# A change to a kernel

A Trainium2 kernel in raw Bass for eight cores. Each change is traced through the code before it is run; then its result is given, and at the end why.

## The inputs

From the reference program:

~~~python
D_MODEL = 1024
BATCH = 8
SEQ = 2048
DEPTH = 4
DEC_BATCH = 128
DEC_SEQ = 1
PAST_LEN = 16384
PAGE_SIZE = 128
CONV_WIDTH = D_MODEL // 2
CONV_HEADS = 8
CONV_K = 3
SSM_WIDTH = D_MODEL // 2
SSM_GROUP = 16
SSM_GROUPS = SSM_WIDTH // SSM_GROUP
SSM_STATE = 64
_FF_RAW = (8 * D_MODEL + 2) // 3
D_FF = ((_FF_RAW + 255) // 256) * 256
N_IN = 3 * CONV_WIDTH + SSM_WIDTH + 2 * D_MODEL
RMS_EPS = 1e-6
DT_MIN = 1e-3
DT_MAX = 1e-1
kernel_name = "gated_conv_s5_hybrid_step"
def setup_inputs(seed: int = 0) -> dict:
    key = jax.random.key(seed)
    ks = jax.random.split(key, 32)
    f32 = jnp.float32
    nrm = lambda k, s, sc: jax.random.normal(k, s, f32) * sc
    lam_im_base = jnp.pi * jnp.arange(SSM_STATE, dtype=f32)
    return {
        "x_prompt": nrm(ks[0], (BATCH, SEQ, D_MODEL), 1.0),
        "x_sample": nrm(ks[1], (DEC_BATCH, DEC_SEQ, D_MODEL), 1.0),
        "state_conv": nrm(ks[2], (DEPTH, DEC_BATCH, CONV_K - 1, CONV_WIDTH), 1.0),
        "state_ssm_re": nrm(ks[3], (DEPTH, DEC_BATCH, SSM_GROUPS, SSM_STATE), 0.5),
        "state_ssm_im": nrm(ks[4], (DEPTH, DEC_BATCH, SSM_GROUPS, SSM_STATE), 0.5),
        "norm1_g": 1.0 + nrm(ks[5], (DEPTH, D_MODEL), 0.02),
        "w_in": nrm(ks[6], (DEPTH, D_MODEL, N_IN), D_MODEL ** -0.5),
        "conv_w": nrm(ks[7], (DEPTH, CONV_K, CONV_WIDTH), CONV_K ** -0.5),
        "conv_b": nrm(ks[8], (DEPTH, CONV_WIDTH), 0.01),
        "ssm_lam_re": -0.5 + nrm(ks[9], (DEPTH, SSM_GROUPS, SSM_STATE), 0.01),
        "ssm_lam_im": lam_im_base + nrm(ks[10], (DEPTH, SSM_GROUPS, SSM_STATE), 0.01),
        "ssm_log_dt": jax.random.uniform(ks[11], (DEPTH, SSM_GROUPS), f32,
                                         math.log(DT_MIN), math.log(DT_MAX)),
        "ssm_b_re": nrm(ks[12], (DEPTH, SSM_GROUPS, SSM_STATE, SSM_GROUP), (2 * SSM_GROUP) ** -0.5),
        "ssm_b_im": nrm(ks[13], (DEPTH, SSM_GROUPS, SSM_STATE, SSM_GROUP), (2 * SSM_GROUP) ** -0.5),
        "ssm_c_re": nrm(ks[14], (DEPTH, SSM_GROUPS, SSM_GROUP, SSM_STATE), SSM_STATE ** -0.5),
        "ssm_c_im": nrm(ks[15], (DEPTH, SSM_GROUPS, SSM_GROUP, SSM_STATE), SSM_STATE ** -0.5),
        "ssm_d": nrm(ks[16], (DEPTH, SSM_WIDTH), 1.0),
        "w_glu": nrm(ks[17], (DEPTH, SSM_WIDTH, SSM_WIDTH), SSM_WIDTH ** -0.5),
        "b_glu": nrm(ks[18], (DEPTH, SSM_WIDTH), 0.01),
        "w_branch": nrm(ks[19], (DEPTH, CONV_WIDTH + SSM_WIDTH, D_MODEL), (D_MODEL // 2) ** -0.5),
        "w_out": nrm(ks[20], (DEPTH, D_MODEL, D_MODEL), (2 * DEPTH * D_MODEL) ** -0.5),
        "norm2_g": 1.0 + nrm(ks[21], (DEPTH, D_MODEL), 0.02),
        "w_gate_up": nrm(ks[22], (DEPTH, D_MODEL, 2 * D_FF), D_MODEL ** -0.5),
        "w_down": nrm(ks[23], (DEPTH, D_FF, D_MODEL), (2 * DEPTH * D_FF) ** -0.5),
        "final_g": 1.0 + nrm(ks[24], (D_MODEL,), 0.02),
    }
~~~

## The kernel

This version passes the check below. Parts that the changes do not touch are left out, as marked.

~~~python
import math
from contextlib import ExitStack
import numpy as np
import concourse.bass as bass
import concourse.mybir as mybir
from concourse.bass_utils import run_bass_kernel_spmd
F32 = mybir.dt.float32
BF16 = mybir.dt.bfloat16
ALU = mybir.AluOpType
AF = mybir.ActivationFunctionType
D = 1024
DEPTH = 4
NS = 16
# ... lines 14 to 62 left out
KINDS = ("proj", "ssm", "sum", "kfp", "par",
         "ut", "vcp", "acc", "ys", "gate", "sig", "silu", "sq", "rstd", "wbf", "bxb", "caf", "kfa", "sstb", "pex",
         "v", "cin", "tap", "ya", "h", "x", "utg", "m", "g", "hbf", "scan", "tw", "cm", "kfd", "fgx", "snew", "pv",
         "msk", "vs", "dd", "snc", "yb", "ysc")
# ... lines 67 to 76 left out
    def wait_ge(self, kind, *key):
        if self.counting:
            return
        v = self.counts.at[(kind,) + key]
        if self.seen.get(kind, 0) < v:
            self.seen[kind] = v
            self.eng.wait_ge(self.counts.sems[kind], v)
# ... lines 84 to 86 left out
    def wait_ge(self, sem, v):
        return self
# ... lines 89 to 112 left out
def build():
    nc = bass.Bass("TRN2", target_bir_lowering=False, dynamic_dma_scratch_size=4096)
    def din(name, shape):
        return nc.dram_tensor(name, list(shape), F32, kind="ExternalInput").ap()
    def dout(name, shape):
        return nc.dram_tensor(name, list(shape), F32, kind="ExternalOutput").ap()
    xp = din("xp", [2, 128, 8, 1024])
    xs = din("xs", [128, 8, NS])
    sst_in = din("sst", [DEPTH, 128, 2, 16, NS])
    scv_in = din("scv", [DEPTH, 128, 2, 4, NS])
    wseq = din("wseq", [DEPTH, 128, WLEN])
    pt_in = din("pt", [128, NPT])
    lam_in = din("lam", [128, 3, 64])
    bst_in = din("bst", [DEPTH, 128, 2, 256])
    bch_in = din("bch", [DEPTH, 4, 32, 512])
    c_in = din("cst", [DEPTH, 128, 2, 256])
    yp = dout("yp", [2, 128, 8, 1024])
    ysm = dout("ysm", [128, 8, NS])
    pconv_o = dout("pconv", [128, DEPTH, 2, 4])
    hc_o = dout("hc", [128, DEPTH, 2, 16])
    sconv_o = dout("sconv_o", [DEPTH, 128, 2, 4, NS])
    ssn_o = dout("ssn_o", [DEPTH, 128, 2, 16, NS])
    chd = nc.dram_tensor("chd", [5, DEPTH, 4, 2, 2, 4, 64], F32, kind="Internal").ap()
    kept = {"w": (8192, BF16), "c": (9216, BF16), "k": (4096, BF16), "t": (4096, F32)}
    kept = {z: nc.dram_tensor("kept_" + z, [DEPTH, 128, n], dt, kind="Internal").ap() for z, (n, dt) in kept.items()}
    es = ExitStack()
    def sb(name, shape, dt=F32):
        return es.enter_context(nc.sbuf_tensor(name, list(shape), dt))
    X = sb("X", [128, 8, NCOL])
    H = sb("H", [128, 8, NCOL], BF16)
    R = sb("R", [128, 16, NCOL], BF16)
    RING = sb("RING", [128, NSLOT, 2048], BF16)
    SCR = sb("SCR", [128, NSCR, 520])
    CIN0 = sb("CIN", [128, 256 + NCOL])
    TW = sb("TW", [128, 2, 16, 128])
    GS = sb("GS", [128, 2, 4, 128])
    HB2 = sb("HBF", [128, 2, 1032], BF16)
    HBF = HB2[:].rearrange("p h (r q k) -> p h r q k", r=2, q=4)
    V = sb("V", [128, 16, 2, 128], BF16)
    VS = sb("VS", [128, 16, NS], BF16)
    WBF = sb("WBF", [128, 2, 2, 16, 128], BF16)
    CAF = sb("CAF", [128, 2, 16, 9, 32], BF16)
    KF = sb("KF", [128, 16, 256], BF16)
    BXB = sb("BXB", [128, 2, 16, 32], BF16)
    PRS = sb("PRS", [128, 5, 512])
    AB = sb("AB", [128, 7, 64])
    HC = sb("HC", [128, DEPTH, 2, 16])
    CONVST = sb("CONVST", [128, DEPTH, 2, 4])
    PT = sb("PT", [128, NPT])
    IDF = sb("IDF", [128, 128])
    ID32 = sb("ID32", [128, 32])
    ONESB = sb("ONESB", [128, 128], BF16)
    MG2 = sb("MG2", [128, 2])
    EPSC = sb("EPSC", [128, 3])
    SST = sb("SST", [128, 2, 16, NS])
    SSTB = sb("SSTB", [128, 2, 16, NS], BF16)
    SNEW = sb("SNEW", [128, 2, 16, NS])
    SCV = sb("SCV", [128, 2, 4, NS])
    CINS = sb("CINS", [128, 4, NS])
    PS = es.enter_context(nc.psum_tensor("ps", [128, 8, 512], F32))
    CH = R[:, 0:2, :].rearrange("p a b -> p (a b)").bitcast(F32)[:, 0:640].rearrange("p (z c) -> p z c", z=10)
    TP = WBF[0:64].rearrange("p a b q c -> p (a b q c)").bitcast(F32)[:, 0:1280].rearrange("p (z c) -> p z c", z=10)
    CIN1 = R[:, 12:16, :].rearrange("p a b -> p (a b)").bitcast(F32)[:, 0:256 + NCOL]
    CINB = (CIN0[:], CIN1)
    CINF = R[:, 12:16, :].rearrange("p a b -> p (a b)").bitcast(F32)[:, 0:2048]
    VF = V[:].rearrange("p q h k -> p (q h k)").bitcast(F32).rearrange("p (f x) -> p f x", f=4)
    HF = [HB2[:, hb, :].bitcast(F32)[:, 0:512] for hb in range(2)]
    PW = (CIN0[:, 0:512], CIN0[:, 512:1024], CINF[:, 0:512], CINF[:, 512:1024])
    PA = (HF[0], HF[1], CINF[:, 1024:1536], CINF[:, 1536:2048])
    def rf32(a, b, n):
        return R[:, a:b, :].rearrange("p a b -> p (a b)").bitcast(F32)[:, 0:n]
    def table_inputs(it):
# ... lines 185 to 191 stand in the diff
                 + [f"{k}{z}" for k in ("keep", "back") for z in "wckt"]
                 + [f"{k}{f}" for k in ("pbt", "pw", "pa4") for f in range(4)])
    sems = {k: es.enter_context(nc.semaphore(f"s_{k}")) for k in KINDS}
    sems.update({k: es.enter_context(nc.semaphore(f"d_{k}")) for k in dma_kinds})
    counts = Counts(sems)
    mark = counts.mark
    state = {"counting": True}
    BANK = {}
    SLOT = {}
    UNIT_END = {}
    def bc(ap, dims, off=0):
        return bass.AP(ap.tensor, ap.offset + off, [list(ap.ap[0])] + [list(x) for x in dims])
    def pcol(name, idx):
        r = PTB[name] + idx
        return PT[:, r:r + 1]
    def half_of(it):
        return it // DEPTH, it % DEPTH
    def blocks(it):
        return BLOCKS[it // DEPTH]
    def has_s(it):
        return it // DEPTH == SAMPLE_HALF
    def x_loaded(W, half, b, c0, n, kt):
        W.wait_ge(f"lx{b}{kt // 4}", half)
        if c0 + n > 1024:
            W.wait_ge("lxs", half)
    WBG = WBF[:].rearrange("p a b q c -> p (a b q c)").bitcast(F32)
    def gate_at(it, j, b, n):
        if it // DEPTH == 0:
            i = (2 * j + b) % 8
            if i < 4:
                return [("wbg", 2 * i + g, WBG[:, 1024 * i + 512 * g:1024 * i + 512 * g + n]) for g in range(2)]
            i -= 4
        else:
            i = (3 * j + b) % 9
            if i < 5:
                return [("wbg", 2 * i + g, WBG[:, 768 * i + 384 * g:768 * i + 384 * g + n]) for g in range(2)]
            i -= 5
        return [("scr", 2 * i + g, SCR[:, 2 * i + g, 0:n]) for g in range(2)]
    def kf_bank(it, r):
        return 7 if it else 4 + r % 4
    def wide(i, c0, n):
        return bc(SCR[:, i, 0:1], [[1, n]], c0)
    TWF = TW[:].rearrange("p r q k -> p (r q k)")
    def sig_at(it, b, mo, n):
        k = 4 * b + mo if it // DEPTH == 0 else (4 * b + mo) % 10
        w = 512 if it // DEPTH == 0 else 384
        return k, TWF[:, w * k:w * k + n]
    def x_before(it, which, kt, b):
        if which == "n2":
            return ("x", it, "wo", kt, b)
        if which == "n1" and it % DEPTH == 0:
            return None
        return ("x", it - 1 if which == "n1" else it, "fd1", kt, b)
    TAILJ = (4, 5, 6, 7)
    def tensor(e):
        W = Waits(e, counts, state["counting"])
        rel = {}
        st = {"u": 0, "banks": list(range(8)), "i": 0}
        def take(b):
            if b in rel:
                W.wait_ge(*rel[b])
            return b
        def ring():
            st["i"] = (st["i"] + 1) % len(st["banks"])
            return take(st["banks"][st["i"]])
        def unit(tag):
            i = st["u"]
            ui = i % NU
            assert UNITS[ui][0] == tag, (tag, UNITS[ui])
            st["u"] = i + 1
            slot = i % NSLOT
            W.wait_ge(f"w{slot}", i)
# ... lines 264 to 297 left out
        def kf_taps(it, r):
            bk = take(kf_bank(it, r))
            W.wait_ge("caf", it, 7, 1)
# ... lines 301 to 309 left out
            rel[bk] = ("kfd", it, r)
        H8 = [(k, k) for k in range(8)]
        def state_in(it, f):
            for bk in (0, 1):
                take(bk)
            if it < DEPTH:
                for hs in range(2):
                    W.wait_ge("wbf", it, 3, hs, 1)
# ... lines 318 to 330 left out
        def state_out(it, f):
# ... lines 332 to 334 left out
            if it < DEPTH:
                W.wait_ge("kfd", it, 7)
# ... lines 337 to 344 left out
            if it < DEPTH:
                W.wait_ge("caf", it, 8, 1)
# ... lines 347 to 558 left out
        def parameters():
            for z in range(10):
# ... lines 561 to 563 left out
                W.wait_ge("pv", "z")
                ins = e.matmul(PS[0:64, bk, 128 * (z % 4):128 * (z % 4) + 128], lhsT=CH[:, z, :], rhs=IDF[:], start=True, stop=True)
                rel[bk] = ("pv", "tp")
            ins.then_inc(*mark("par"))
        W.wait_ge("msk", "aff")
# ... lines 569 to 573 left out
        for it in range(NIT):
# ... lines 575 to 588 left out
    def scalar(e):
        W = Waits(e, counts, state["counting"])
# ... lines 591 to 599 left out
        def norm(it, which, n_id, b, c0, n):
            W.wait_ge("msk", "id")
# ... lines 602 to 623 left out
        def inputs(it):
            if it:
                W.wait_ge("keepw", it - 1)
            for f in range(4):
                for hs in (1, 0):
                    for g2 in range(2):
                        yield ("cm", it, "w", f, hs)
                        W.wait_ge("cm", it, "w", f, hs)
                        src = table_inputs(it)[0 if hs else 1][f]
                        act(WBF[:, hs, :, 4 * f:4 * f + 4, 64 * g2:64 * g2 + 64], src.rearrange("p (z q x) -> p z q x", z=2, q=4), AF.Copy,
                            scale=MG2[:, g2:g2 + 1]).then_inc(*mark("wbf", it, f, hs, g2))
        def outputs_begin(it):
            if it:
                W.wait_ge("keepc", it - 1)
            for g2 in range(2):
                h = slice(64 * g2, 64 * g2 + 64)
                yield ("cm", it, "bx")
                W.wait_ge("cm", it, "bx")
                act(BXB[h, :, :, 16 * g2:16 * g2 + 16], PQ[1][h], AF.Copy).then_inc(*mark("bxb", it, g2))
            yield from outputs(it, 0, 0)
        def outputs(it, m0, m1):
            for m in range(m0, m1 + 1):
                src = STC if m == 0 else PQ[1 + m % 2]
                for g2 in range(2):
                    h = slice(64 * g2, 64 * g2 + 64)
                    yield ("cm", it, "c", m)
                    W.wait_ge("cm", it, "c", m)
                    act(CAF[h, :, :, m, 16 * g2:16 * g2 + 16], src[h], AF.Copy).then_inc(*mark("caf", it, m, g2))
        def tables(it):
            yield from inputs(it)
            yield from outputs_begin(it)
            yield from outputs(it, 1, 8)
        def run(g):
            for _ in g:
                pass
        def kf_taps(it, r):
            if it:
                W.wait_ge("keepk", it - 1)
            W.wait_ge("kfp", it, r)
            act(KF[:, 2 * r:2 * r + 2, 128:256], PS[:, kf_bank(it, r), :].rearrange("p (q c) -> p q c", q=2)[:, :, 128:256], AF.Copy).then_inc(*mark("kfa", it, r, 3))
            for s4 in range(3):
                h = slice(32 * s4, 32 * s4 + 32)
                act(KF[h, 2 * r:2 * r + 2, 32 * s4 + 32:128], PS[h, kf_bank(it, r), :].rearrange("p (q c) -> p q c", q=2)[:, :, 32 * s4 + 32:128],
                    AF.Copy).then_inc(*mark("kfa", it, r, s4))
        def mixer(it):
            half, l = half_of(it)
            blks = blocks(it)
            nb = len(blks)
            if has_s(it):
                W.wait_ge("sst", l)
                act(SSTB[:], SST[:], AF.Copy).then_inc(*mark("sstb", it))
            def v_copy(f, b, c0, n):
                if b == 0:
                    slot(2 * (f % 2), ("cin", it, f, nb - 1), it, "v", f)
                    slot(2 * (f % 2) + 1, ("cin", it, f, nb - 1), it, "v+", f)
                W.wait_ge("proj", it, "v", f, b)
                act(wide(2 * (f % 2), c0, n), PS[:, BANK[it, "v", f, b], 0:n], AF.Copy).then_inc(*mark("vcp", it, f, b))
            def u_copy(f):
                if it:
                    W.wait_ge("ssm", it - 1, 3, "y", 1)
                for i in range(2):
                    W.wait_ge("proj", it, "u", f, i)
                    q = 4 * f + 2 * i
                    act(V[:, q:q + 2, :, :].rearrange("p q h k -> p (q h k)"), PS[:, BANK[it, "u", f, i], :], AF.Copy).then_inc(*mark("ut", it, f, i))
                if has_s(it):
                    W.wait_ge("proj", it, "us", f)
                    if it % DEPTH:
                        W.wait_ge("ssm", it - 1, "sy")
                    for rg in range(4):
                        act(VS[96:128, 4 * f + rg, :], PS[32 * rg:32 * rg + 32, BANK[it, "us", f], 0:NS], AF.Copy).then_inc(*mark("vs", it, f, rg))
            def taps_begin(f):
                i = 4 + 2 * (f % 2)
                slot(i, ("ya", it, f, nb - 1), it, "acc", f)
                slot(i + 1, ("ya", it, f, nb - 1), it, "acc+", f)
                ncol = 1040 if has_s(it) else 1024
                for b in range(nb):
                    W.wait_ge("cin", it, f, b)
                act(wide(i, 0, ncol), CINB[f % 2][:, 256:256 + ncol], AF.Identity, scale=pcol("cw", l * 12 + 8 + f),
                    bias=pcol("cb", l * 4 + f)).then_inc(*mark("acc", it, f))
            def gelu(f):
                if f > 1:
                    for bi in range(2):
                        W.wait_ge("ssm", it, f, "y", bi)
                        act(R[:, UT + f, 512 * bi:512 * bi + 512], PS[:, 2 + bi, :], AF.Gelu).then_inc(*mark("yb", it, f, bi))
                    return
                for rg in range(4):
                    W.wait_ge("ssm", it, f, "y", rg // 2)
                    for s4 in range(4):
                        src = PS[32 * s4:32 * s4 + 32, 2 + rg // 2, 256 * (rg % 2):256 * (rg % 2) + 256].rearrange("p (h k) -> p h k", h=2)
                        dst = bc(R[32 * rg:32 * rg + 32, YS + f, 128 * s4:128 * s4 + 1], [[512, 2], [1, 128]])
                        act(dst, src, AF.Gelu).then_inc(*mark("ys", it, f, rg, s4))
            def gate(j, b, c0, n):
                if j == 0:
                    W.wait_ge("ssm", it, 3, "b")
                    if it < DEPTH:
                        W.wait_ge("keepw", it)
                for (name, (kind, i, at), g) in zip(("ga", "gs"), gate_at(it, j, b, n), range(2)):
                    slot((kind, i) if kind == "wbg" else i, ("m", it, j, b), it, name, j, b)
                    W.wait_ge("proj", it, name, j, b)
                    act(at, PS[:, BANK[it, name, j, b], 0:n], AF.Sigmoid).then_inc(*mark("gate", it, j, b, g))
            for b, (c0, n) in enumerate(blks):
                v_copy(0, b, c0, n)
                v_copy(1, b, c0, n)
# ... lines 727 to 733 stand in the diff
                v_copy(2, b, c0, n)
            taps_begin(2)
            for b, (c0, n) in enumerate(blks):
                v_copy(3, b, c0, n)
            if it:
                gelu(0)
            taps_begin(3)
# ... lines 741 to 751 stand in the diff
                W.wait_ge("ssm", it, "sb")
                if l:
                    W.wait_ge("ssn", it - 1)
                act(SNEW[:].rearrange("p r q t -> p (r q t)"), PS[:, BANK[it, "sb"], :], AF.Copy).then_inc(*mark("snc", it))
                W.wait_ge("ssm", it, "sy")
                for rg in range(4):
                    act(R[32 * rg:32 * rg + 32, YS:YS + 4, 1024:1024 + NS],
                        PS[96:128, BANK[it, "sy"], 0:16 * NS].rearrange("p (f r t) -> p r f t", f=4, r=4)[:, rg], AF.Gelu).then_inc(*mark("ys", it, "s", rg))
            ahead = [(j, b) for j in range(8) for b in range(nb)][:8 if nb == 2 else 9]
            for i, (j, b) in enumerate(ahead):
                gate(j, b, *blks[b])
                if i == nb - 1:
                    gelu(2)
                if i == 2 * nb - 1:
                    gelu(3)
            W.wait_ge("scan", it, 3, "end")
            if it < DEPTH:
                W.wait_ge("keept", it)
            for b, (c0, n) in enumerate(blks):
                for mo in range(4):
                    k, at = sig_at(it, b, mo, n)
                    slot(("tw", k), ("utg", it, b, mo), it, "sig", b, mo)
                    W.wait_ge("proj", it, "glu", b, mo)
                    act(at, PS[:, BANK[it, "glu", b, mo], 0:n], AF.Sigmoid, bias=pcol("bg", l * 4 + mo), scale=1.0).then_inc(*mark("sig", it, b, mo))
            for j, b in [(j, b) for j in range(8) for b in range(nb)][len(ahead):]:
                gate(j, b, *blks[b])
        def ffn(it):
            blks = blocks(it)
            nb = len(blks)
            st = {"k": 0, "step": 0}
            g = tables(it + 1) if it + 1 < DEPTH else None
            nxt = next(g) if g is not None else None
            def step():
                nonlocal nxt
                st["step"] += 1
                for _ in range(2):
                    if nxt is not None and STEP.get(nxt, 999) < st["step"] - 1:
                        nxt = next(g, None)
            def silu(t, b, c0, n):
                i = slot(st["k"] % 5 + 3, ("g", it, t, b), it, "silu", t, b)
                st["k"] += 1
                W.wait_ge("proj", it, "g", t, b)
                act(SCR[:, i, 0:n], PS[:, BANK[it, "g", t, b], 0:n], AF.Silu).then_inc(*mark("silu", it, t, b))
            for pi, (t0, nt) in enumerate(FFN_PASSES):
                k0 = 0
                if pi == 0:
                    for b, (c0, n) in enumerate(blks):
                        for t in range(2):
                            silu(t, b, c0, n)
                    for b, (c0, n) in enumerate(blks):
                        silu(2, b, c0, n)
                    k0 = 3
                for t in range(t0 + k0, t0 + nt):
                    for b, (c0, n) in enumerate(blks):
                        silu(t, b, c0, n)
                        step()
                if pi == 1:
                    while nxt is not None:
                        nxt = next(g, None)
                for j in range(8 if pi == 0 else 4):
                    for b in range(nb):
                        if pi == 0:
                            step()
                        elif nb * j + b < 8 and it + 1 < DEPTH:
                            kf_taps(it + 1, nb * j + b)
        def parameters():
            v = PRS[:].rearrange("p a b -> p (a b)")
            def col(z):
                return v[:, 64 * z:64 * z + 64]
            W.wait_ge("msk", "id")
            W.wait_ge("pv", "in")
            act(col(3), col(2), AF.Exp).then_inc(*mark("pex", "dt"))
            W.wait_ge("pv", "th")
# ... lines 825 to 831 left out
        for it in range(NIT):
# ... lines 833 to 845 left out
    def vector(e):
        W = Waits(e, counts, state["counting"])
# ... lines 848 to 857 left out
        def norm(it, which, n_id, b, c0, n, kts=range(8)):
# ... lines 859 to 885 left out
            e.tensor_copy(TW[:, 0, :, 0:1], AB[:, 4, q0:q0 + 16].rearrange("p (q o) -> p q o", o=1)).then_inc(*own())
            yield
            e.tensor_copy(TW[:, 1, :, 0:1], AB[:, 5, q0:q0 + 16].rearrange("p (q o) -> p q o", o=1)).then_inc(*own())
            done()
            n_ = 1
            tb = PRS[:].rearrange("p a b -> p (a b)")
            while n_ < 128:
                z1 = tb[:, 0:16 * n_].rearrange("p (q k) -> p q k", q=16)
                z2 = tb[:, 1024:1024 + 16 * n_].rearrange("p (q k) -> p q k", q=16)
                ar_, ai_ = TW[:, 0, :, 0:n_], TW[:, 1, :, 0:n_]
                br_ = bc(TW[:, 0, :, n_ - 1:n_], [[128, 16], [0, n_]])
                bi_ = bc(TW[:, 1, :, n_ - 1:n_], [[128, 16], [0, n_]])
                yield
                tt(z1, ar_, br_, ALU.mult).then_inc(*own())
                yield
                tt(z2, ai_, bi_, ALU.mult).then_inc(*own())
                yield
                done()
                tt(TW[:, 0, :, n_:2 * n_], z1, z2, ALU.subtract).then_inc(*own())
                done()
                yield
                tt(z1, ar_, bi_, ALU.mult).then_inc(*own())
                yield
                tt(z2, ai_, br_, ALU.mult).then_inc(*own())
                yield
                done()
                tt(TW[:, 1, :, n_:2 * n_], z1, z2, ALU.add).then_inc(*(own() if n_ < 64 else mark("tw", it)))
                done()
                if n_ == 64:
                    W.wait_ge("tw", it)
                n_ *= 2
            yield
        def cmul(it, out, s, mr, mi, *name):
            P, Q = PQ[3], PQ[4]
            yield
            tt(P, s, mr, ALU.mult).then_inc(*own())
            yield
            tt(Q, bass.AP(s.tensor, s.offset + 256, [list(s.ap[0]), [-256, 2], [1, 256]]), mi, ALU.mult).then_inc(*own())
            yield
            done()
            tt(out[:, 0, :], P[:, 0, :], Q[:, 0, :], ALU.subtract).then_inc(*own())
            yield
            tt(out[:, 1, :], P[:, 1, :], Q[:, 1, :], ALU.add).then_inc(*mark("cm", it, *name))
            STEP["cm", it, *name] = st["step"]
            W.wait_ge("cm", it, *name)
        def inputs(it):
            for f in range(4):
                B_, P_, A_ = (t[f] for t in table_inputs(it))
                pb, pw = (t.rearrange("p (z x) -> p z x", z=2) for t in (B_, P_))
                W.wait_ge(f"pbt{f}", it)
                W.wait_ge(f"pw{f}", it)
                yield from cmul(it, pb, pb, bc(P_, [[0, 2], [1, 256]]), bc(P_, [[0, 2], [1, 256]], 256), "w", f, 1)
                W.wait_ge(f"pa4{f}", it)
                yield from cmul(it, pw, pb, bc(A_, [[0, 2], [1, 256]]), bc(A_, [[0, 2], [1, 256]], 256), "w", f, 0)
        def v4(t):
            return t.rearrange("p z (q c) -> p z q c", q=16)
        def cmul_s(it, out, s, zr, zi, conj, *name):
            P, Q = PQ[3], PQ[4]
            q0 = 16 * (it % DEPTH)
            def cmr(z):
                return bc(AB[:, z, q0:q0 + 16], [[0, 2], [1, 16], [0, 16]])
            yield
            tt(v4(P), v4(s), cmr(zr), ALU.mult).then_inc(*own())
            yield
            sw = bass.AP(s.tensor, s.offset + 256, [list(s.ap[0]), [-256, 2], [16, 16], [1, 16]])
            tt(v4(Q), sw, cmr(zi), ALU.mult).then_inc(*own())
            yield
            done()
            tt(out[:, 0, :], P[:, 0, :], Q[:, 0, :], ALU.add if conj else ALU.subtract).then_inc(*own())
            yield
            tt(out[:, 1, :], P[:, 1, :], Q[:, 1, :], ALU.subtract if conj else ALU.add).then_inc(*mark("cm", it, *name))
            STEP["cm", it, *name] = st["step"]
# ... lines 958 to 971 stand in the diff
                    W.wait_ge("bxb", it, 1)
                if m > 2:
                    W.wait_ge("caf", it, m - 2, 1)
                yield from cmul_s(it, PQ[1 + m % 2], STC if m == 1 else PQ[1 + (m - 1) % 2], 0, 1, True, "c", m)
        def skips(it):
            yield
            done()
            r0 = PTB["d"] + 16 * (it % DEPTH)
            tt(PRS[:, 3, :].rearrange("p (q c) -> p q c", q=16), bc(ID32[:, 0:1], [[0, 16], [1, 32]]), bc(PT[:, r0:r0 + 1], [[1, 16], [0, 32]]),
               ALU.mult).then_inc(*mark("dd", it))
        def tables(it):
            yield from turns(it)
            yield from inputs(it)
            yield from outputs_begin(it)
            yield from outputs(it, 1, 8)
            yield from skips(it)
        def run(g):
            for _ in g:
                pass
        def kf_skip(it, r):
            W.wait_ge("dd", it)
            W.wait_ge("kfa", it, r, 2)
            for s4 in range(4):
                h = slice(32 * s4, 32 * s4 + 32)
                m = mark("kfd", it, r) if s4 == 3 else own()
                tt(KF[h, 2 * r:2 * r + 2, 32 * s4:32 * s4 + 32], PS[h, kf_bank(it, r), :].rearrange("p (q c) -> p q c", q=2)[:, :, 32 * s4:32 * s4 + 32],
                   PRS[h, 3, :].rearrange("p (q c) -> p q c", q=16)[:, 2 * r:2 * r + 2, :], ALU.add).then_inc(*m)
        def mixer(it):
            half, l = half_of(it)
            blks = blocks(it)
            nb = len(blks)
            sample = has_s(it)
            def cin(f):
                for b, (c0, n) in enumerate(blks):
                    cin1(f, b, c0, n)
            def cin1(f, b, c0, n):
                W.wait_ge("proj", it, "c", f, b)
                W.wait_ge("vcp", it, f, b)
                if f > 1 or it:
                    before = (it, f - 2) if f > 1 else (it - 1, f + 2)
                    W.wait_ge("acc", *before)
                    W.wait_ge("tap", *before)
                tt(CINB[f % 2][:, 256 + c0:256 + c0 + n], PS[:, BANK[it, "c", f, b], 0:n], wide(2 * (f % 2), c0, n), ALU.mult).then_inc(*mark("cin", it, f, b))
            def taps(f):
                CB = CINB[f % 2]
                w0, w1 = pcol("cw", l * 12 + f), pcol("cw", l * 12 + 4 + f)
                acc = wide(4 + 2 * (f % 2), 0, NCOL)
                def row(a):
                    return CB[:, 128 * a:128 * a + 256].rearrange("p (r k) -> p r k", r=2)
                W.wait_ge("cin", it, f, nb - 1)
                e.tensor_copy(row(0)[:, :, 1:128], row(8)[:, :, 0:127]).then_inc(*own())
                e.tensor_copy(row(0)[:, :, 0:1], CONVST[:, l, :, f:f + 1]).then_inc(*own())
                done()
                e.tensor_copy(CONVST[:, l, :, f:f + 1], row(8)[:, :, 127:128]).then_inc(*own())
                W.wait_ge("acc", it, f)
                stt(acc[:, 0:1024], CB[:, 128:1152], w1, acc[:, 0:1024], ALU.mult, ALU.add).then_inc(*own())
                done()
                if sample:
                    sa = acc[:, 1024:1040]
                    if f == 0 and it % DEPTH:
                        W.wait_ge("scs1", it - 1)
                    e.tensor_copy(CINS[:, f, :], CB[:, 1280:1296]).then_inc(*mark("tap", it, f, "s"))
                    W.wait_ge("scv", l)
                    stt(sa, SCV[:, 1, f, :], w1, sa, ALU.mult, ALU.add).then_inc(*own())
                    done()
                    stt(sa, SCV[:, 0, f, :], w0, sa, ALU.mult, ALU.add).then_inc(*own())
                stt(acc[:, 0:1024], CB[:, 0:1024], w0, acc[:, 0:1024], ALU.mult, ALU.add).then_inc(*mark("tap", it, f))
            def ya(f):
                acc = wide(4 + 2 * (f % 2), 0, NCOL)
                done()
                W.wait_ge("tap", it, f)
                for b, (c0, n) in enumerate(blks):
                    W.wait_ge("proj", it, "zb", f, b)
                    tt(R[:, YA + f, c0:c0 + n], acc[:, c0:c0 + n], PS[:, BANK[it, "zb", f, b], 0:n], ALU.mult).then_inc(*mark("ya", it, f, b))
            def scan(f):
# ... lines 1047 to 1060 left out
                if f == 0:
                    if it < DEPTH:
                        W.wait_ge("kfd", it, 7)
                else:
                    W.wait_ge("scan", it, f - 1, "end")
                tt(v1, psg, Cb, ALU.mult).then_inc(*mark("scan", it, f, "v1"))
                tt(v2, psx, Sb, ALU.mult).then_inc(*mark("scan", it, f, "v2"))
                W.wait_ge("scan", it, f, "v2")
                tt(GS[:, 0], v1[:, 0], v2[:, 0], ALU.add).then_inc(*mark("scan", it, f, "g0"))
                tt(GS[:, 1], v1[:, 1], v2[:, 1], ALU.subtract).then_inc(*mark("scan", it, f, "g1"))
            def scan_rest(f):
                hb = f % 2
                qs = slice(4 * f, 4 * f + 4)
                if f > 1:
                    W.wait_ge("ssm", it, f - 2, "y", 1)
                e.tensor_copy(HBF[:, hb, :, :, 0:1], HC[:, l, :, qs].rearrange("p r (q o) -> p r q o", o=1)).then_inc(*own())
                W.wait_ge("scan", it, f, "g1")
                for ri in range(2):
                    for q in range(4):
                        e.tensor_tensor_scan(
                            out=GS[:, ri, q, :], data0=bc(AB[:, 6, 16 * l + 4 * f + q:16 * l + 4 * f + q + 1], [[0, 128]]), data1=GS[:, ri, q, :],
                            initial=HC[:, l, ri, 4 * f + q:4 * f + q + 1], op0=ALU.mult, op1=ALU.add).then_inc(*own())
            def scan_end(f):
                hb = f % 2
                qs = slice(4 * f, 4 * f + 4)
                v1 = PRS[:, 0:2, :].rearrange("p r (q k) -> p r q k", q=4)
                v2 = PRS[:, 2:4, :].rearrange("p r (q k) -> p r q k", q=4)
                Cb = bc(TW[:, 0, qs, :], [[0, 2], [128, 4], [1, 128]])
                Sb = bc(TW[:, 1, qs, :], [[0, 2], [128, 4], [1, 128]])
                g0 = GS[:, 0, 0, 0:1]
                gx = bass.AP(g0.tensor, g0.offset + 512, [list(g0.ap[0]), [-512, 2], [128, 4], [1, 128]])
                done()
                tt(v1, GS[:, :, :, :], Cb, ALU.mult).then_inc(*own())
                tt(v2, gx, Sb, ALU.mult).then_inc(*own())
                done()
                tt(HBF[:, hb, 0, :, 1:129], v1[:, 0], v2[:, 0], ALU.subtract).then_inc(*mark("hbf", it, f, 0))
                tt(HBF[:, hb, 1, :, 1:129], v1[:, 1], v2[:, 1], ALU.add).then_inc(*mark("hbf", it, f, 1))
                def o1(t):
                    return t[:, :, 127]
                tt(HC[:, l, 0, qs], o1(v1[:, 0]), o1(v2[:, 0]), ALU.subtract).then_inc(*own())
                tt(HC[:, l, 1, qs], o1(v1[:, 1]), o1(v2[:, 1]), ALU.add).then_inc(*mark("scan", it, f, "end"))
            def gather(f):
                W.wait_ge("yb", it, f, 1)
                for rg in range(4):
                    for s4 in range(4):
                        src = R[32 * s4:32 * s4 + 32, UT + f, 256 * rg:256 * rg + 256].rearrange("p (h k) -> p h k", h=2)
                        dst = bc(R[32 * rg:32 * rg + 32, YS + f, 128 * s4:128 * s4 + 1], [[512, 2], [1, 128]])
                        e.tensor_copy(dst, src).then_inc(*mark("ysc", it, f, 4 * rg + s4))
            def sample_ssm():
                ar = bc(AB[:, 0, 16 * l:16 * l + 16], [[1, 16], [0, NS]])
                ai = bc(AB[:, 1, 16 * l:16 * l + 16], [[1, 16], [0, NS]])
                t1 = PRS[:, 0, 0:256].rearrange("p (q t) -> p q t", t=NS)
                t2 = PRS[:, 0, 256:512].rearrange("p (q t) -> p q t", t=NS)
                W.wait_ge("sst", l)
                W.wait_ge("scan", it, 3, "end")
                W.wait_ge("snc", it)
                for ri in range(2):
                    tt(t1, SST[:, ri], ar, ALU.mult).then_inc(*own())
                    tt(t2, SST[:, 1 - ri], ai, ALU.mult).then_inc(*own())
                    done()
                    tt(SNEW[:, ri], SNEW[:, ri], t1, ALU.add).then_inc(*own())
                    done()
                    tt(SNEW[:, ri], SNEW[:, ri], t2, ALU.subtract if ri == 0 else ALU.add).then_inc(*(mark("snew", it) if ri else own()))
                    if ri == 0:
                        done()
            def merge(j, b, c0, n):
                (_, _, ga), (_, _, gs) = gate_at(it, j, b, n)
                W.wait_ge("gate", it, j, b, 1)
                W.wait_ge("proj", it, "oa", j, b)
                tt(ga, ga, PS[:, BANK[it, "oa", j, b], 0:n], ALU.mult).then_inc(*mark("m", it, j, b, "a"))
                W.wait_ge("proj", it, "ob", j, b)
                tt(gs, gs, PS[:, BANK[it, "ob", j, b], 0:n], ALU.mult).then_inc(*mark("m", it, j, b, "b"))
                W.wait_ge("m", it, j, b, "b")
                tt(R[:, MT[j], c0:c0 + n], ga, gs, ALU.add).then_inc(*mark("m", it, j, b))
            for b, (c0, n) in enumerate(blks):
                cin1(0, b, c0, n)
                cin1(1, b, c0, n)
# ... lines 1138 to 1158 stand in the diff
                    scan_end(f)
            else:
                taps(1)
                scan(0)
                scan_rest(0)
                ya(0)
                scan_end(0)
                ya(1)
                scan(1)
                scan_rest(1)
                cin(2)
                taps(2)
                scan_end(1)
                cin(3)
                scan(2)
                scan_rest(2)
                taps(3)
                ya(2)
                ya(3)
                scan_end(2)
                scan(3)
                scan_rest(3)
                scan_end(3)
            gather(2)
            gather(3)
            if sample:
                sample_ssm()
            for b, (c0, n) in enumerate(blks):
                for mo in range(4):
                    W.wait_ge(*(("ys", it, mo, 3, 3) if mo < 2 else ("ysc", it, mo, 15)))
                    if c0 + n > 1024:
                        W.wait_ge("ys", it, "s", 3)
                    W.wait_ge("sig", it, b, mo)
                    tt(R[:, UT + mo, c0:c0 + n], R[:, YS + mo, c0:c0 + n], sig_at(it, b, mo, n)[1], ALU.mult).then_inc(*mark("utg", it, b, mo))
            for j in range(8):
                for b, (c0, n) in enumerate(blks):
                    merge(j, b, c0, n)
        def tail(it, what, which, n_it, n_id):
            blks = blocks(it)
            nb = len(blks)
            for b, (c0, n) in enumerate(blks):
                for j in TAILJ[:2]:
                    add_x(it, what, j, b, c0, n)
                if b == 0:
                    for j in TAILJ[2:]:
                        add_x(it, what, j, b, c0, n)
                else:
                    pc0, pn = blks[b - 1]
                    norm(n_it, which, n_id, b - 1, pc0, pn, range(0, 2))
                    add_x(it, what, TAILJ[2], b, c0, n)
                    norm(n_it, which, n_id, b - 1, pc0, pn, range(2, 4))
                    add_x(it, what, TAILJ[3], b, c0, n)
                    norm(n_it, which, n_id, b - 1, pc0, pn, range(4, 8))
            if which != "n2":
                norm(n_it, which, n_id, nb - 1, *blks[nb - 1])
        def ffn(it):
            blks = blocks(it)
            nb = len(blks)
            st["step"] = 0
            g = tables(it + 1) if it + 1 < DEPTH else None
            def step(n):
                st["step"] += 1
                if g is not None:
                    for _ in range(n):
                        next(g, None)
            def glu(t, t0, b, c0, n):
                i = SLOT[it, "silu", t, b]
                W.wait_ge("silu", it, t, b)
                W.wait_ge("proj", it, "up", t, b)
                tt(R[:, t - t0, c0:c0 + n], SCR[:, i, 0:n], PS[:, BANK[it, "up", t, b], 0:n], ALU.mult).then_inc(*mark("g", it, t, b))
            for pi, (t0, nt) in enumerate(FFN_PASSES):
                k0 = 0
# ... lines 1231 to 1253 left out
        def parameters():
# ... lines 1255 to 1263 left out
            e.tensor_copy(v[:, 0:192], AB[:, 4:7, :].rearrange("p a b -> p (a b)")).then_inc(*mark("pv", "in"))
            W.wait_ge("pv", "in")
            W.wait_ge("pex", "dt")
            tt(a, lr, dt, ALU.mult).then_inc(*own())
            tt(th, li, dt, ALU.mult).then_inc(*mark("pv", "th"))
# ... lines 1269 to 1319 left out
            e.tensor_copy(col(19), CH[:, 9, :]).then_inc(*mark("pv", "z"))
# ... lines 1321 to 1324 left out
            e.tensor_copy(TP[:, 8:10, :], PS[0:64, 7, 0:256].rearrange("p (z c) -> p z c", z=2)).then_inc(*mark("pv", "tp"))
# ... lines 1326 to 1328 left out
        W.wait_ge("msk")
        e.tensor_reduce(out=MG2[:], in_=IDF[:].rearrange("p (r g c) -> p g r c", r=4, g=2), axis=mybir.AxisListType.XY, op=ALU.add).then_inc(*own())
        e.tensor_reduce(out=ID32[:], in_=IDF[:].rearrange("p (r c) -> p c r", r=4), axis=mybir.AxisListType.X, op=ALU.add).then_inc(*mark("pv", "mg"))
        norm(0, "n1", 0, 1, *blocks(0)[1])
        for it in range(NIT):
# ... lines 1334 to 1349 left out
    def gpsimd(e):
        W = Waits(e, counts, state["counting"])
# ... lines 1352 to 1359 left out
        e.memset(IDF[:], 0.0).then_inc(*mark("msk", "id"))
        W.wait_ge("msk", "id")
        e.affine_select(out=IDF[:], in_=IDF[:], pattern=[[-1, 128]], compare_op=ALU.not_equal, fill=1.0, base=0, channel_multiplier=1).then_inc(*mark("msk", "aff"))
# ... lines 1363 to 1369 left out
        e.memset(KF[:], 0.0).then_inc(*mark("msk"))
# ... lines 1371 to 1373 left out
    def sync(e):
        W = Waits(e, counts, state["counting"])
# ... lines 1376 to 1408 left out
        def keep(it):
            W.wait_ge("tw", it)
            e.dma_start(out=kept["t"][it], in_=tiles["t"]).then_inc(*mark("keept", it, by=16))
            W.wait_ge("wbf", it, 3, 0, 1)
            e.dma_start(out=kept["w"][it], in_=tiles["w"]).then_inc(*mark("keepw", it, by=16))
            W.wait_ge("caf", it, 8, 1)
            e.dma_start(out=kept["c"][it], in_=tiles["c"]).then_inc(*mark("keepc", it, by=16))
            W.wait_ge("kfa", it, 7, 2)
            W.wait_ge("kfd", it, 7)
# ... lines 1418 to 1435 left out
        def sample_in(it):
# ... lines 1437 to 1442 left out
            e.dma_start(out=SST[:], in_=sst_in[l]).then_inc(*mark("sst", l, by=16))
# ... lines 1444 to 1446 left out
        def sample_out(it):
# ... lines 1448 to 1451 left out
            e.dma_start(out=ssn_o[l], in_=SNEW[:]).then_inc(*mark("ssn", it, by=16))
# ... lines 1453 to 1456 left out
        W.wait_ge("pv", "tp")
# ... lines 1458 to 1464 left out
        for it in range(NIT):
# ... lines 1466 to 1569 left out
~~~

## The check

Each version is built for the chip and then run in the instruction-level simulator with its race detector on. The run must end, and the outputs must be finite and agree with the reference within bounds. A version can fail by a data race, a semaphore race, a deadlock, NaN or inf, wrong values, a read of memory that it has not written, or a refusal by the build. The simulator fills memory that was never written with NaN and refuses most reads of bytes that still belong to an earlier tile.

## Change 1, to the kernel above

~~~diff
--- before.py
+++ after.py
@@ -185,7 +185,7 @@
         if it:
             return [VF[:, f, :] for f in range(4)], PW, PA
         return ([rf32(4, 8, 2048)[:, 512 * f:512 * f + 512] for f in range(4)], [rf32(8, 12, 2048)[:, 512 * f:512 * f + 512] for f in range(4)],
-                (HF[0], HF[1], rf32(2, 3, 512), rf32(3, 4, 512)))
+                (HF[0], HF[1], SST[:].rearrange("p r q t -> p (r q t)"), SNEW[:].rearrange("p r q t -> p (r q t)")))
     dma_kinds = ([f"w{i}" for i in range(NSLOT)] + [f"lx{b}{k}" for b in range(3) for k in range(2)]
                  + ["lxs", "lam", "pt", "bst", "cst", "sst", "scv",
                     "chd", "yst", "ystb", "scs0", "scs1", "ssn", "out"]
@@ -727,7 +727,14 @@
             taps_begin(0)
             u_copy(0)
             taps_begin(1)
+            if it == 0:
+                W.wait_ge("msk")
+                W.wait_ge("pv", "mg")
+                run(outputs_begin(0))
+                run(outputs(0, 1, 1))
             u_copy(1)
+            if it == 0:
+                run(outputs(0, 2, 8))
             u_copy(2)
             u_copy(3)
             for b, (c0, n) in enumerate(blks):
@@ -741,11 +748,9 @@
             if it:
                 gelu(1)
             else:
-                W.wait_ge("msk")
-                W.wait_ge("pv", "mg")
-                run(tables(0))
                 for r in range(8):
                     kf_taps(0, r)
+                run(inputs(0))
                 gelu(0)
                 gelu(1)
             if has_s(it):
@@ -958,14 +963,12 @@
             W.wait_ge("cm", it, *name)
         def outputs_begin(it):
             W.wait_ge("bst", it)
-            W.wait_ge("wbf", it, 2, 0, 1)
             yield from cmul_s(it, PQ[1], STB, 2, 3, False, "bx")
             yield
             W.wait_ge("cst", it)
             e.tensor_scalar(out=STC[:, 1, :], in0=STC[:, 1, :], scalar1=-1.0, scalar2=None, op0=ALU.mult, op1=ALU.bypass).then_inc(*mark("cm", it, "c", 0))
             STEP["cm", it, "c", 0] = st["step"]
             W.wait_ge("cm", it, "c", 0)
-            W.wait_ge("wbf", it, 3, 0, 1)
         def outputs(it, m0, m1):
             for m in range(m0, m1 + 1):
                 if m == 2:
@@ -1138,21 +1141,23 @@
             taps(0)
             if it == 0:
                 taps(1)
+                run(outputs_begin(0))
+                run(outputs(0, 1, 8))
                 ya(0)
                 ya(1)
+                W.wait_ge("caf", 0, 8, 1)
                 run(turns(0))
                 cin(2)
                 taps(2)
                 cin(3)
                 taps(3)
-                run(inputs(0))
                 ya(2)
                 ya(3)
-                run(outputs_begin(0))
-                run(outputs(0, 1, 8))
                 run(skips(0))
                 for r in range(8):
                     kf_skip(0, r)
+                W.wait_ge("kfd", 0, 7)
+                run(inputs(0))
                 for f in range(4):
                     scan(f)
                     scan_rest(f)
~~~

### Trace

1. The hunks in order.
 - `table_inputs(0)`: the third tuple's f=2,3 entries move from R rows 2 and 3 to SST and SNEW, each viewed as [128, 512] F32.
 - Scalar `mixer`, `it == 0`: `outputs_begin(0)` and `outputs(0, 1, 1)` run before `u_copy(1)`, and `outputs(0, 2, 8)` after it (cm, bxb, caf; BXB, CAF, PQ).
 - Scalar, later: `run(tables(0))` goes; `kf_taps(0, r)` now precedes `inputs(0)` (kfa, wbf; KF, WBF, banks 4 to 7).
 - Vector `outputs_begin`: the two wbf waits go, for every `it`.
 - Vector `mixer`, `it == 0`: outputs move before `ya(0)`, a wait on caf 8 precedes `turns(0)`, and `inputs(0)` moves behind `kf_skip` and a wait on kfd 7 (PRS, TW, R).

2. SST as a table. SST is [128, 2, 16, 16], so 2*16*16 = 512 floats per partition; SNEW is the same. `rf32(2, 3, 512)` had the same shape and dtype, and `bc(A_, ..., 256)` reaches 256+255 = 511, which is inside. The operands are SBUF reads by the Vector engine and are legal. Bytes are present once `W.wait_ge(f"pa4{f}", it)` passes, provided the DMA destination follows `table_inputs`; that DMA is in left-out lines.

3. Who else touches SST and SNEW while `inputs(0)` needs them? `e.dma_start(out=SST[:], in_=sst_in[l])` sits in `sample_in`, and the readers need `has_s(it)`. `gate_at` uses width 512 in half 0 and 384 in half 1, which fits samples in the second half, at it=4 to 7. SNEW is first written by snc there. Where the first `sample_in` is issued is left out, so an early prefetch cannot be excluded from print alone.

4. Why the move? `ya(2)` and `ya(3)` write `R[:, YA + f, ...]`, and both now precede `inputs(0)`. The old R rows 2 and 3 would be lost if YA is 0; its value is left out. B_ and P_ stay in R rows 4 to 11. Among the writers of YS and UT are gelu, gather and the utg products, and scalar `gelu(0)` now stands after `run(inputs(0))`. The scalar's last input step waits on cm (0, "w", 3, 0), after which vector reads of those tables are over.

5. Outputs, run by hand. Vector: `taps(0)`, `taps(1)`, bx. `taps(1)` needs acc 1, which scalar `taps_begin(1)` issued before its own `outputs_begin`. Scalar then waits on cm bx, c0, c1, all of which vector makes without a caf wait. At m=2 vector waits on bxb 1; at m=3 on caf 1, which scalar has finished before `u_copy(1)`. At m=4 vector needs caf 2, so scalar must get through `u_copy(1)`, which needs proj u 1. At m=8 it needs caf 6, then `ya(0)` starts.

6. Can proj u 1 depend on `ya(0)` through a bank? Vector now holds `ya(0)` and `ya(1)` back. Their zb outputs take 2*2 = 4 banks; u 0 and u 1 take 2 each. All together are 8, so a ring of eight would hold zb 0, zb 1, u 0 and u 1 once the v and c banks are released by vcp and cin, both already done, but how many banks the ring has at this point is left out. `u_copy(2)` and `u_copy(3)` follow caf 8 on the scalar, but vector's last outputs need only cm and caf 6. The tensor order itself is left out.

7. The buffer PRS. `turns` uses `tb[:, 0:16*n_]` and `tb[:, 1024:...]`, at n_=64 rows 0 to 3. If PQ lies in PRS, scalar may still read PQ[1] for m=8. `W.wait_ge("caf", 0, 8, 1)` closes that, since the scalar's earlier reads precede it on its strict FIFO queue. The vector's own P and Q reads close with `W.wait_ge("cm", it, *name)` at the end of `cmul_s`.

8. `skips(0)` writes PRS row 3 after `turns`, behind `done()`. `kf_skip` reads row 3, and `inputs(0)` may write PQ[3] in the same place. The Trainium skill's VectorE page says the pipeline drain does not make a same-engine dependence safe, so a wait is wanted; the new `W.wait_ge("kfd", 0, 7)` supplies it. Afterwards `scan(0)` writes rows 0 to 3, behind cm of the last input. HBF, which holds HF[0] and HF[1], is written in `scan_rest`, later still.

9. Where do STB and STC live, and what does their DMA wait for? `outputs_begin` waits on bst and cst, now before tw is marked. If those loads waited on `tw` of the same iteration, the new order would stop for ever. The definitions and the loads are left out. The printed `keep(0)` waits on tw first, but it stores tables and is not shown as coming before bst 0.

10. The kf chain: tensor `kf_taps` needs caf 7; scalar `kf_taps` needs kfp; vector `kf_skip` needs dd and kfa; kfd 7 opens `inputs(0)`; that gives wbf, which `state_in` awaits. If tensor issued `state_in(0, 0)` ahead of the kf taps, the chain would close on itself. Vector always ran `kf_skip` before `scan(0)`, and `scan(0)` waits on kfd 7, which fits taps first; the tensor order is not printed. Bank reuse, r=4 on bank 4, waits on kfd 0, which vector reaches without inputs.

11. The removed wbf waits for it of 1 and above. They guarded PQ writes, yet scalar `inputs` reads V, CIN0 and CINF, not PQ. PQ[1] at m=2 is guarded by bxb, later ones by caf m-2. `cin1` overwrites CIN0 only after vcp, a later scalar instruction than every table read. caf 6 also follows every wbf on the scalar. No hazard is left by the removal.

12. Further waits. Scalar waits on `msk` and `pv mg` before the first CAF write, so CAF, MG2 and the KF memset are in place. `keep(0)` awaits tw, wbf, caf, kfa, kfd in that order; wbf now comes later, and nothing that wbf needs is seen to wait on keep. The ring weights go from F32 DRAM to BF16 SBUF, a cast that the DMA page allows only on the GpSimd queue, so a blocked sync queue does not hold them.

13. Weighing. No printed line shows a fault. The riskiest new access is the table product writing PQ[3] after dd, closed by `W.wait_ge("kfd", 0, 7)`. The remaining doubt is a cycle through unseen tensor or sync lines, first bst against tw, then `state_in` against the taps; a race on SST comes after. The forecast is a pass, with deadlock as the leading alternative.

Verdict before the run: it passes the check (chance of passing: 66 in 100).

### Result

The version passed the check.

## Why change 1 passed

A near version failed with a data race:

~~~text
RaceCondition: Single-core race (core 0)
WRITE(PRS) without proper synchronization with prior op READ(PRS) which is DVE instruction #240, but this WRITE is only synchronized with DVE instructions through #239.
Prior Instruction I-33109 : DVE TensorTensor out=[dt.bfloat16@KF_set+2048:[[4096, 32], [256, 2], [1, 32]]] in=[dt.float32@ps_set+2048:[[4096, 32], [256, 2], [1, 32]], dt.float32@PRS_set+1792:[[2560, 32], [1, 64]]] op=AluOpType.add  update:S[s_v]++1
[cut]
~~~

From that version to this one:

~~~diff
--- before.py
+++ after.py
@@ -1157,4 +1157,5 @@
                 for r in range(8):
                     kf_skip(0, r)
+                W.wait_ge("kfd", 0, 7)
                 run(inputs(0))
                 for f in range(4):
~~~

The moved `run(inputs(0))` now follows `kf_skip(0, r)`. `kf_skip` reads `PRS[h, 3, :]`, and the table product in `cmul` writes `P` and `Q` before any `done()` of its own. `W.wait_ge("kfd", 0, 7)` between them holds the writes until the last skip has finished. In the old order `inputs(0)` came before `skips(0)`, and the next PRS writer, `scan(0)`, waits on kfd 7.

The near version differs only by that wait. Its message names a read at PRS+1792: 3·512 + 64·4, hence r=4, and KF+2048 = 512·4 with no column offset gives s4=0. That is DVE instruction #240, so #239 is r=3, s4=3, which marks kfd 3. The bound of #239 fits the code: `kf_bank` gives r=3 and r=7 bank 7, `take` makes the r=7 taps wait for kfd 3, and `kf_skip(0, 7)` waits for the resulting kfa. The reads of r=4 to 7, 16 instructions, stay unordered.

The writing instruction is cut from the message. Among the printed lines only the `P` and `Q` products of `inputs(0)` can write PRS between `kf_skip` and the kfd 7 wait of `scan(0)`; which of them was reported is not shown, and the definition of `PQ` is left out. The VectorE page of the Trainium skill says that the drain does not make a same-engine read after a write safe without a semaphore; the detector's message asks the same of a write after a read.

On a chip. No chip run of this version is shown, and a pass in the simulator leaves that open.

The trace in hindsight. Step 8 decided it: it put the `kf_skip` read of PRS row 3 against the `PQ[3]` write and closed the pair with the added wait. The near run confirms the read and the need for the wait; that the write is the one into `PQ[3]` stays inferred. It did not work out how far the order reached without that wait.

Step 8 widens its source: the VectorE page speaks of a read after a write, not of every same-engine dependence, and the pair here is a write after a read. That this pair needs a wait is shown by the detector's message.

Steps 3, 4, 6, 9, 10 and 12 rested partly on left-out lines: the first `sample_in`, `YA`, the tensor order, the bst and cst loads, the GpSimd queue. Step 11's purpose for the removed waits is a guess. The pass settles, for the simulator, that neither bst against tw nor `state_in` against the taps forms a cycle, and that SST and SNEW do not race with the sample loads.

To carry over. When a block that writes shared scratch is moved behind same-engine readers of it, find a semaphore wait or an explicit drain covering the last reader; waits reached through another engine's bank reuse may cover only the earlier trips.
